# A change to a kernel

A Trainium2 kernel in raw Bass. Each change is traced through the code before it is run; then its result is given, and at the end why.

## The inputs

From the reference program:

~~~python
D_MODEL = 1024
BATCH = 1
SEQ = 512
DEPTH = 2
GRID_W = 64
CTX_LEN = 256
N_AB = (DEPTH + 1) // 2
N_C = DEPTH // 2
A_HEADS = 8
A_KV_HEADS = 2
A_HEAD_DIM = 64
A_WIDTH = A_HEADS * A_HEAD_DIM
A_KV_WIDTH = A_KV_HEADS * A_HEAD_DIM
WINDOW = 128
Q_BLOCK = WINDOW
ROPE_BASE = 10000.0
B_WIDTH = D_MODEL // 2
CONV_W = 3
AB_IN_WIDTH = 2 * A_WIDTH + 2 * A_KV_WIDTH + 4 * B_WIDTH
AB_OUT_WIDTH = A_WIDTH + B_WIDTH
C_HEADS = 8
C_KEY_DIM = 128
C_VAL_DIM = D_MODEL // C_HEADS
C_F_WIDTH = C_HEADS * C_KEY_DIM
C_I_WIDTH = C_HEADS * C_VAL_DIM
C_IN_WIDTH = 3 * C_F_WIDTH + 2 * C_I_WIDTH
CHUNK = 32
DEEPNORM_ALPHA = (2 * DEPTH) ** 0.25
DEEPNORM_BETA = (8 * DEPTH) ** -0.25
LN_EPS = 1e-5
RMS_EPS = 1e-6
HEAD_DIM = 64
N_ATTN_HEADS = 8
N_KV_GROUPS = 2
GQA_RATIO = N_ATTN_HEADS // N_KV_GROUPS
ATTN_WIDTH = N_ATTN_HEADS * HEAD_DIM
N_MLP_GROUPS = 8
MLP_WIDTH = N_MLP_GROUPS * HEAD_DIM
MIX_WIDTH = ATTN_WIDTH + MLP_WIDTH
KV_WIDTH = N_KV_GROUPS * HEAD_DIM
N_BRANCH = 3
def setup_inputs(seed=0):
    out = dict(first_inputs(seed))
    for name, value in second_inputs(seed + 1).items():
        if name != "x":
            out[name + "_2"] = value
    return out
def setup_inputs(seed=0):
    import zlib
    import numpy as np
    out = dict(_drawn_inputs(seed))
    spreads = {}
    factors = {'ctx': 4.593,
     'sink_ab': 64.0,
     'gnorm_c': 8.0,
     'cmp_b1_2': 3.194,
     'gmlp_ln_g_2': 4.847,
     'gmlp_ln_b_2': 24.143,
     'conv_b_2': 2.672,
     'ple_norm_g_2': 7.341,
     'cmp_b2_2': 2.941}
    for name, (base, spread) in spreads.items():
        noise = np.random.default_rng([zlib.crc32(name.encode()), seed]).standard_normal(out[name].shape)
        drawn = base * np.exp(spread * noise) if base else spread * noise
        out[name] = __import__('jax').numpy.asarray(drawn.astype(out[name].dtype))
    for name, factor in factors.items():
        out[name] = (out[name] * factor).astype(out[name].dtype)
    return out
~~~

## The kernel

This version passes the check below. Parts that the changes do not touch are left out, as marked.

~~~python
import numpy as np
from contextlib import ExitStack
import concourse.bass as bass
from concourse import mybir
P = 128
D = 1024
L = 512
LC = 256
T = L + LC
KT = D // P
HD = 64
NH = 8
NT4 = 4
# ... lines 14 to 17 left out
FT = FF // P
# ... lines 19 to 25 stand in the diff
LN_EPS = 1e-5
RMS_EPS = 1e-6
NEG = -1e30
ASCALE = HD ** -0.5
KSCALE = P ** -0.5
SEG_ADA = [("ada0", 12), ("ada1", 12)]
# ... lines 32 to 35 left out
    at, out = 0, {}
# ... lines 37 to 40 left out
U0, NU0 = first_units(SEG_ADA)
U1, NU1 = first_units(SEG_AB)
UC, NUC = first_units(SEG_C)
# ... lines 44 to 47 left out
    at, out = 0, {}
# ... lines 49 to 52 left out
V1, NV1 = columns([("c", 8), ("cc", 8), ("b_ada0", 24), ("b_ada1", 24), ("ln_g0", 8), ("ln_b0", 8), ("ln_g1", 8),
                   ("ln_b1", 8), ("conv", 12), ("gnorm", 1)])
# ... lines 55 to 57 left out
CF, NCF = columns([("ident", P), ("ones", P), ("r1", P), ("r2", P), ("reset", L), ("one", LC), ("eps", 2)])
CG, NCG = columns([("tri", P), ("cos2", L), ("sin2", L), ("cosc", 64), ("sinc", 64), ("fold", 64)])
CA, NCA = columns([("cos1", L), ("sin1", L)])
CB, NCB = columns([("ident", P), ("up", P), ("low", P), ("cmp", NB * 32), ("scan", 2 * 8 * P)])
class Sems:
    def __init__(self, nc, es, tag):
        def sem(name):
            return es.enter_context(nc.semaphore(f"{name}_{tag}"))
        self.load = sem("load")
        self.load2 = sem("load2")
        self.store = sem("store")
        self.act_step = sem("act_step")
        self.dve_step = sem("dve_step")
        self.pe_tile = sem("pe_tile")
        self.act_out = sem("act_out")
        self.dve_out = sem("dve_out")
# ... lines 74 to 76 left out
        self.normed = sem("normed")
        self.flipped = sem("flipped")
        self.used = sem("used")
        self.copied = sem("copied")
        self.mixed = sem("mixed")
        self.squares = sem("squares")
        self.sums = sem("sums")
        self.ready = sem("ready")
# ... lines 85 to 93 left out
        self.summed = sem("summed")
# ... lines 95 to 108 left out
        self.res_scaled = sem("res_scaled")
        self.res_next = sem("res_next")
        self.rms_root = sem("rms_root")
# ... lines 112 to 119 stand in the diff
        self.turned = sem("turned")
        self.layer_var = sem("layer_var")
        self.layer_root = sem("layer_root")
        self.operand = sem("operand")
# ... lines 124 to 126 left out
        self.kept = sem("kept")
# ... lines 128 to 134 stand in the diff
    O = mybir.AluOpType
    AX = mybir.AxisListType.X
    es = ExitStack()
    with es:
# ... lines 139 to 141 left out
        cf = sb("cf", NCF)
        cb = sb("cb", NCB, bf16)
        v1 = sb("v1", NV1)
        mod = sb("mod", 2 * 48)
        cond = sb("cond", 32)
        psb = es.enter_context(nc.psum_tensor("ps", [P, 8 * 512], f32))
        X = xb_[:, :].rearrange("p (k t) -> p k t", k=KT)
        PS = psb[:, :].rearrange("p (b n) -> p b n", b=8)
# ... lines 150 to 157 left out
        def modv(l, part, who, j):
            c = l * 48 + (part * 8 + j) * 2 + who
            return mod[:, c:c + 1]
        ident, ones = const("ident"), const("ones")
        class Carve:
            def __init__(self, at, memory):
                self.at, self.memory = at, memory
            def __call__(self, n):
# ... lines 166 to 168 left out
                return self.memory[:, a:a + n]
        sets = [Sems(nc, es, "a"), Sems(nc, es, "b")]
# ... lines 171 to 200 stand in the diff
                self.arrived, self.hi, self.split = arrived, hi, split
            def raw(self, n):
                return self.raws[n % RAW]
            def high(self, n):
                return self.highs[n % SLOTS]
            def low(self, n):
# ... lines 207 to 216 stand in the diff
                    self.fetch(sp, src, n)
            def split_high(self, act, n, free=None):
                act.wait_ge(self.arrived[n % RAW], 16 * (n // RAW + 1))
                if free:
                    act.wait_ge(*free)
                nc.scalar.activation(self.high(n), self.raw(n), A.Copy).then_inc(self.hi, 1)
            def split_low(self, eng, n, by_pool=False):
                eng.wait_ge(self.hi, n + 1)
                (nc.gpsimd if by_pool else nc.vector).tensor_tensor(self.low(n), self.raw(n), self.high(n).bitcast(f32), O.subtract)\
                    .then_inc(self.split, 1)
# ... lines 227 to 232 left out
        class SplitTiles:
            def __init__(self, S, src, high, low):
# ... lines 235 to 359 stand in the diff
        x_high, x_low = shsb("x_high", KT * T, f32r), shsb("x_low", KT * T, f32r)
        xh = [x_high[:, k * T:(k + 1) * T] for k in range(KT)]
        xl = [x_low[:, k * T:(k + 1) * T] for k in range(KT)]
# ... lines 363 to 369 left out
        def absb(name, cols, dt=f32):
            return ab.enter_context(nc.sbuf_tensor(name, [P, cols], dt))
        ab_raw, ab_high, ab_low = absb("ab_raw", UNIT), absb("ab_high", UNIT, f32r), absb("ab_low", UNIT, f32r)
        ab_stream = SplitStream([place_raw[:, :], ab_raw[:, :]], [place_high[:, :], ab_high[:, :]],
                                [place_low[:, :], ab_low[:, :]], w_arrived[0:2], w_hi, w_split)
        arena1 = absb("arena1", 19300)
# ... lines 376 to 379 left out
        yin_at = c.at
        yin = c(KT * T).rearrange("p (j t) -> p j t", j=KT)
        ca = c(NCA)
        esink = c(16)
        nsink = esink[:, 0:8]
        ab_mark = c.at
        UP = T + 4
# ... lines 387 to 400 stand in the diff
                     + [("xb", j) for j in range(1, 4)] + [("cg", j) for j in range(4)]
# ... lines 402 to 413 left out
            with nc.Block() as block:
# ... lines 415 to 427 stand in the diff
                        if i >= 4:
                            old = tiles[i - 4]
                            pe.wait_ge(S.dve_out if old[0] in by_dve else S.act_out, count(old))
# ... lines 431 to 441 left out
                        if t[0] == "v":
                            for m in range(6):
                                ts = slice(m * P, (m + 1) * P)
                                for k in range(KT):
                                    last = product3(ps[:, ts], xh[k][:, ts], xl[k][:, ts], wh[:, k, :], wl[:, k, :],
                                                    k == 0, k == KT - 1)
# ... lines 448 to 462 stand in the diff
                            u = n // 2 + 1
                            ab_stream.split_high(act, u0 + u, (S.pe_tile, unit_done[u - SLOTS]) if u >= SLOTS else None)
# ... lines 465 to 472 left out
                def _(dve):
                    steps = [0]
                    def link(ins):
                        steps[0] += 1
                        ins.then_inc(S.dve_step, 1)
                        dve.wait_ge(S.dve_step, steps[0])
# ... lines 479 to 499 left out
                    def rotate(j):
# ... lines 501 to 503 left out
                            .then_inc(S.dve_out, 1)
# ... lines 505 to 516 stand in the diff
                                link(nc.vector.memset(upad, 0.0))
                        elif kind == "cg":
# ... lines 519 to 521 left out
        def stage_ab_attention():
# ... lines 523 to 534 left out
            for n in range(NQ):
                loc = list(range(max(0, n - 1), min(NB - 1, n + 1) + 1)) if n < NB else []
                for rp in range(2):
                    G = 2 * n + rp
# ... lines 539 to 559 left out
            with nc.Block() as block:
                @block.sync
                def _(sp):
                    sp.sem_clear(N.range)
# ... lines 564 to 628 left out
                def _(act):
# ... lines 630 to 646 left out
                    def copy(u):
                        G, part, cs, ks = units[u]
                        w = len(cs) * len(ks) * P
                        if u >= 2:
# ... lines 651 to 653 left out
                            else:
                                act.wait_ge(S.used, middles)
                        for g in range(2):
# ... lines 657 to 662 stand in the diff
                            if s in last_of:
# ... lines 664 to 669 stand in the diff
                    def link(ins):
                        steps[0] += 1
                        ins.then_inc(S.dve_step, 1)
                        dve.wait_ge(S.dve_step, steps[0])
# ... lines 674 to 725 left out
                    for s in range(NU_ + LAG + 1):
# ... lines 727 to 734 left out
                        if s > LAG:
# ... lines 736 to 742 stand in the diff
            sq, total = c(KT * L).rearrange("p (k t) -> p k t", k=KT), c(L)
            assert c.at <= yin_at
            c = Carve(ab_mark, arena1)
            ring = [c(UNIT) for _ in range(3)]
# ... lines 747 to 757 left out
            with nc.Block() as block:
                @block.sync
                def _(sp):
                    def unit(u):
                        if u >= 3:
                            sp.wait_ge(S.used, u - 2)
                        sp.dma_start(ring[u % 3], d["w1"][U0["ada1"] + u]).then_inc(w_arrived[2 + u % 3], 16)
# ... lines 765 to 787 left out
                def _(pool):
                    done = [0]
                    def add(out, a, b):
# ... lines 791 to 793 left out
                        nc.gpsimd.tensor_tensor(out, a, b, O.add).then_inc(S.pooled, 1)
                    def gather(who, k):
                        out = total[:, 0:(L, LC)[who]]
# ... lines 797 to 806 stand in the diff
                        pool.wait_ge(S.squares, k + 2)
                        add(sq[:, k, :], sq[:, k, :], sq[:, k + 1, :])
                    pool.wait_ge(S.sums, 1)
# ... lines 810 to 820 stand in the diff
                    for k in range(0, KT, 2):
                        low(1, k)
                @block.tensor
                def _(pe):
                    def tile(i):
                        u, cols, ts = u0 + i // 2, slice((i % 2) * P, (i % 2 + 1) * P), spans[i // KT]
                        if i >= 4:
                            pe.wait_ge(S.dve_out, i - 3)
# ... lines 829 to 839 stand in the diff
                        if u == 0:
                            pe.wait_ge(S.act_step, 1)
# ... lines 842 to 849 left out
                    def flip(b):
                        pe.wait_ge(S.act_out, b + 1)
                        if b == 4:
                            pe.wait_ge(S.ready, 2)
                        for j in range(4):
                            last = nc.tensor.matmul(PS[:, 7, 8 * b + 2 * j:8 * b + 2 * j + 2],
# ... lines 856 to 875 stand in the diff
# ... lines 876 to 892 left out
                def _(act):
# ... lines 894 to 900 left out
                    def squares(who):
                        if who:
                            act.wait_ge(S.sums, 2)
                        for k in range(KT):
                            act.wait_ge(S.layer_var, KT * who + k + 1)
                            nc.scalar.activation(sq[:, k, 0:(L, LC)[who]], X[:, k, spans[who]], A.Square)\
                                .then_inc(S.squares, 1)
                    def root(who):
# ... lines 909 to 916 stand in the diff
                    act.wait_ge(S.ready, 1)
                    nc.scalar.activation(cond_[:, :, 0:2], v1[:, 0:16].rearrange("p (w k) -> p k w", w=2), A.Silu)\
                        .then_inc(S.act_step, 1)
# ... lines 920 to 929 left out
                    split(u0 + 6)
# ... lines 931 to 944 stand in the diff
                    turn(4)
# ... lines 946 to 953 stand in the diff
                    steps = [0]
                    def link(ins):
                        steps[0] += 1
                        ins.then_inc(S.dve_step, 1)
                        dve.wait_ge(S.dve_step, steps[0])
# ... lines 959 to 964 left out
                    def low(n):
                        ab_stream.split_low(dve, n)
# ... lines 967 to 1017 left out
                    for k in range(KT):
# ... lines 1019 to 1040 stand in the diff
        def stage_out1():
            S, N = stage_sems()
            u0 = UC["c_out"]
            yt = [v[:, 0:L] for v in xh], [v[:, 0:L] for v in xl]
            tiles_in = SplitTiles(S, [yh[:, k, :] for k in range(KT)], *yt)
            with nc.Block() as block:
                @block.sync
# ... lines 1048 to 1056 stand in the diff
                        nc.scalar.activation(X[:, k, 0:L], X[:, k, 0:L], A.Identity, bias=vec1("ln_b0", k),
                                             scale=vec1("ln_g0", k)).then_inc(S.res_scaled, 1)
# ... lines 1059 to 1087 left out
        def stage_layer_norm(l, W, sq, tmp, start=None):
# ... lines 1089 to 1092 left out
            with nc.Block() as block:
                @block.sync
                def _(sp):
                    sp.sem_clear(N.range)
                    if start:
                        sp.wait_ge(S.load, start(sp, S))
# ... lines 1099 to 1124 left out
                def _(dve):
# ... lines 1126 to 1132 left out
                    dve.wait_ge(S.dve_step, 1)
                    dve.wait_ge(S.squares, KT)
# ... lines 1135 to 1141 stand in the diff
        ab.close()
        hgrn = ExitStack()
        def csb(name, cols, dt=f32):
            return hgrn.enter_context(nc.sbuf_tensor(name, [P, cols], dt))
# ... lines 1146 to 1190 left out
                def _(sp):
                    sp.sem_clear(N.range)
                    c_stream.load(sp, src_c, RAW, UC["c_out"] + 2 + RAW)
                @block.gpsimd
                def _(pool):
                    for n in range(SLOTS, UC["c_out"] + 2):
                        c_stream.split_low(pool, n, by_pool=True)
# ... lines 1198 to 1200 left out
                    def link(ins):
                        steps[0] += 1
                        ins.then_inc(S.dve_step, 1)
                        dve.wait_ge(S.dve_step, steps[0])
# ... lines 1205 to 1349 left out
                    def link(ins):
                        steps[0] += 1
                        ins.then_inc(S.act_step, 1)
                        act.wait_ge(S.act_step, steps[0])
                    def high(units):
                        for n in units:
                            m = n - SLOTS
                            c_stream.split_high(act, n, (S.pe_tile, 10 * (m // 10) + UNIT_DONE[m % 10]))
# ... lines 1358 to 1588 left out
        rows = c(NR2)
# ... lines 1590 to 1595 left out
        sq = c(KT * L).rearrange("p (k t) -> p k t", k=KT)
# ... lines 1597 to 1633 left out
            def high(self, n):
                s = (self.count(n) - 1) % SLOTS
                return w_high[:, s * UNIT:(s + 1) * UNIT]
            def low(self, n):
                s = (self.count(n) - 1) % SLOTS
                return w_low[:, s * UNIT:(s + 1) * UNIT]
            def fetch(self, sp, n):
                sp.dma_start(self.raw(n), d["w2"][n // NU2, ORDER2[n % NU2], :, :]).then_inc(w_arrived[n % RAW], 16)
            def start(self, sp):
                sp.sem_clear(w_range)
                for n in range(RAW):
                    self.fetch(sp, n)
# ... lines 1646 to 1653 left out
            def arrived(self, eng, n):
                eng.wait_ge(w_arrived[n % RAW], 16 * (n // RAW + 1))
# ... lines 1656 to 1671 left out
        raw, high, low = stream2.raw, stream2.high, stream2.low
        split_low = stream2.split_low
        def split_high(act, S, a, n):
            stream2.split_high(act, n, S.pe_tile, n - SLOTS - a + 1)
# ... lines 1676 to 1730 left out
                    def _(sp):
                        sp.sem_clear(N.range)
                        stream2.load(sp, base + 2, base + 16)
# ... lines 1734 to 1755 left out
                        def unit(name):
                            n = base + unit_of[name]
                            return [v.rearrange("p (k n) -> p k n", k=KT) for v in (stream2.high(n), stream2.low(n))]
# ... lines 1759 to 1892 left out
                            last = nc.tensor.matmul(sc[:, n, :, :, :].rearrange("p g r k -> p (g r) k"), constb("ident"), m, start=False, stop=(n % 2 == 1))
# ... lines 1894 to 1900 left out
                                last = nc.tensor.transpose(flat("turn")[:, (2 * n + g) * P:(2 * n + g + 1) * P],
                                                           e[:, n, g, :], ident)
# ... lines 1903 to 1981 left out
                        def link(ins):
                            steps[0] += 1
                            ins.then_inc(S.dve_step, 1)
                            dve.wait_ge(S.dve_step, steps[0])
                        def low(n):
                            stream2.split_low(dve, base + n)
# ... lines 1988 to 2146 left out
                    def _(sp):
                        sp.sem_clear(N.range)
# ... lines 2149 to 2247 left out
                        def link(ins):
                            steps[0] += 1
                            ins.then_inc(S.dve_step, 1)
                            dve.wait_ge(S.dve_step, steps[0])
# ... lines 2252 to 2629 left out
                        def link(ins):
                            steps[0] += 1
                            ins.then_inc(S.dve_step, 1)
                            dve.wait_ge(S.dve_step, steps[0])
# ... lines 2634 to 2655 left out
                        def join(m, s):
                            finished(f"dn{8 + m}{'AB'[s]}")
                            v = fbuf[:, 2 * m:2 * m + 2, halves[s]]
                            nc.vector.tensor_tensor(v, v, half_bank(s, m), O.add).then_inc(S.joined, 1)
# ... lines 2660 to 2769 left out
        S, N = stage_sems()
        with nc.Block() as block:
            @block.sync
            def _(sp):
                sp.dma_start(d["out"], X[:, :, 0:L]).then_inc(S.store, 16)
                sp.wait_ge(S.store, 16)
# ... lines 2776 to 2825 left out
    ca = np.concatenate([np.tile(np.cos(ang), (2, 1)), np.tile(np.sin(ang), (2, 1))], axis=1).astype(np.float32)
# ... lines 2827 to 2865 left out
    parts = np.split(w, 5, axis=1)
# ... lines 2867 to 2876 left out
        q, kc, vc, ks, vs, kw, vw, zg, zu, zv = np.split(
            w, np.cumsum([512, 128, 128, 128, 128, 128, 128, 24, 512]), axis=1)
# ... lines 2879 to 2926 left out
~~~

## The check

Each version is built for the chip and then run in the instruction-level simulator with its race detector on. The run must end, and the outputs must be finite and agree with the reference within bounds. A version can fail by a data race, a semaphore race, a deadlock, NaN or inf, wrong values, a read of memory that it has not written, or a refusal by the build. The simulator fills memory that was never written with NaN and refuses most reads of bytes that still belong to an earlier tile. The race detector takes semaphore waits and drains, with what follows from them, as order. Queue order serves between TensorE's matmuls and transposes, except in the row-tile case below; on another engine it does not order a compute instruction's write after an earlier compute instruction's read, whatever the distance. It also counts as data races, when nothing orders them, two engines on one PSUM bank and 32-partition quadrant, reads included; two matmuls from different row tiles of one tiling mode into one bank and quadrant; and two Pool instructions in which different Q7 cores both read or both write the same 16 partitions, the cores being counted from each operand's start partition. A wait on an engine's compute instruction covers its earlier compute instructions. Most reads of SBUF or PSUM bytes last written under another tensor's name are refused, padding included.

## Change 1, to the kernel above

~~~diff
--- before.py
+++ after.py
@@ -19,7 +19,7 @@
 NCMP = 31
 UNIT = 2048
 HALF = UNIT // 2
-RING0 = 8
+RING0 = 12
 RAW = 2
 SLOTS = 2
 ALPHA = 4 ** 0.25
@@ -112,8 +112,6 @@
         self.rms_step = sem("rms_step")
         self.rms_scaled = sem("rms_scaled")
         self.rms_high = sem("rms_high")
-        self.rms_odd = sem("rms_odd")
-        self.rms_even = sem("rms_even")
         self.blocks = sem("blocks")
         self.gate_split = sem("gate_split")
         self.rtok = sem("rtok")
@@ -128,7 +126,7 @@
         self.joined = sem("joined")
         self.pooled = sem("pooled")
         self.range = range(self.load.num, self.pooled.num + 1)
-        assert len(self.range) == 64
+        assert len(self.range) == 62
 def program(nc, d):
     f32, f32r, bf16 = mybir.dt.float32, mybir.dt.float32r, mybir.dt.bfloat16
     A = mybir.ActivationFunctionType
@@ -171,30 +169,16 @@
         w_arrived = [es.enter_context(nc.semaphore(f"w_arrived{i}")) for i in range(RING0)]
         w_hi = es.enter_context(nc.semaphore("w_hi"))
         w_split = es.enter_context(nc.semaphore("w_split"))
+        x_arrived = [es.enter_context(nc.semaphore(f"x_arrived{i}")) for i in range(4)]
         c_hi = es.enter_context(nc.semaphore("c_hi"))
         c_split = es.enter_context(nc.semaphore("c_split"))
         w_used = es.enter_context(nc.semaphore("w_used"))
         w_range = range(w_arrived[0].num, w_used.num + 1)
-        assert len(w_range) == RING0 + 5
+        assert len(w_range) == RING0 + 9
         turn = [0]
         def stage_sems():
             turn[0] += 1
             return sets[turn[0] % 2], sets[(turn[0] + 1) % 2]
-        class Ring:
-            def __init__(self, memory, slots, total, first):
-                self.memory, self.slots, self.total, self.first = memory, slots, total, first
-            def unit(self, n):
-                return self.memory[:, (n % self.slots) * UNIT:(n % self.slots + 1) * UNIT]
-            def start(self, sp):
-                sp.sem_clear(w_range)
-                for n in range(self.slots):
-                    sp.dma_start(self.unit(n), d["w1"][self.first + n]).then_inc(w_arrived[n], 16)
-            def issue(self, sp, a, b, tile_done, per_unit=1):
-                for n in range(a + self.slots, min(b + self.slots, self.total)):
-                    sp.wait_ge(tile_done, (n - self.slots - a + 1) * per_unit)
-                    sp.dma_start(self.unit(n), d["w1"][self.first + n]).then_inc(w_arrived[n % self.slots], 16)
-            def arrived(self, pe, n):
-                pe.wait_ge(w_arrived[n % self.slots], 16 * (n // self.slots + 1))
         class SplitStream:
             def __init__(self, raws, highs, lows, arrived, hi, split):
                 self.raws, self.highs, self.lows = raws, highs, lows
@@ -207,10 +191,6 @@
                 return self.lows[n % SLOTS]
             def fetch(self, sp, src, n):
                 sp.dma_start(self.raw(n), src(n)).then_inc(self.arrived[n % RAW], 16)
-            def start(self, sp, src):
-                sp.sem_clear(w_range)
-                for n in range(RAW):
-                    self.fetch(sp, src, n)
             def load(self, sp, src, a, b):
                 for n in range(a, b):
                     sp.wait_ge(self.split, n - RAW + 1)
@@ -235,125 +215,18 @@
                 self.S, self.src, self.high, self.low = S, src, high, low
             def split_high(self, act, k):
                 nc.scalar.activation(self.high[k], self.src[k], A.Copy).then_inc(self.S.rms_high, 1)
-            def split_low(self, eng, which, k):
-                if k >= 0 and k % 2 == which:
-                    eng.wait_ge(self.S.rms_high, k + 1)
-                    (nc.vector if which else nc.gpsimd).tensor_tensor(
-                        self.low[k], self.src[k], self.high[k].bitcast(f32), O.subtract)\
-                        .then_inc(self.S.rms_odd if which else self.S.rms_even, 1)
+            def split_low(self, dve, k):
+                dve.wait_ge(self.S.rms_high, k + 1)
+                nc.vector.tensor_tensor(self.low[k], self.src[k], self.high[k].bitcast(f32), O.subtract)\
+                    .then_inc(self.S.operand, 1)
             def on_act(self, act):
-                for k in range(KT):
+                for k in range(len(self.src)):
                     self.split_high(act, k)
             def on_dve(self, dve):
-                for k in range(KT):
-                    self.split_low(dve, 1, k)
-            def on_pool(self, pool):
-                for k in range(KT):
-                    self.split_low(pool, 0, k)
+                for k in range(len(self.src)):
+                    self.split_low(dve, k)
             def tile(self, pe, k):
-                if k % 2:
-                    pe.wait_ge(self.S.rms_odd, k // 2 + 1)
-                else:
-                    pe.wait_ge(self.S.rms_even, k // 2 + 1)
-        ada = ExitStack()
-        ada_ring = Ring(ada.enter_context(nc.sbuf_tensor("ada_ring", [P, RING0 * UNIT], f32)), RING0, 12, 0)
-        arena0 = ada.enter_context(nc.sbuf_tensor("arena0", [P, 24 * P], f32))
-        padded = ada.enter_context(nc.sbuf_tensor("padded", [P, KT * 32], f32))
-        picks = ada.enter_context(nc.sbuf_tensor("picks", [P, 2], f32))
-        raw_cb = ada.enter_context(nc.sbuf_tensor("raw_cb", [P, NCB], f32))
-        cond_pad = padded[:, :].rearrange("p (k x) -> p k x", k=KT)
-        def stage_load():
-            S, N = stage_sems()
-            with nc.Block() as block:
-                @block.sync
-                def _(sp):
-                    sp.sem_clear(N.range)
-                    sp.dma_start(v1[:, :], d["v1"]).then_inc(S.load, 16)
-                    sp.dma_start(cf[:, :], d["cf"]).then_inc(S.load, 16)
-                    ada_ring.start(sp)
-                    sp.wait_ge(S.load, 32)
-                @block.scalar
-                def _(act):
-                    act.wait_ge(S.load, 32)
-                    act.wait_ge(S.ready, 1)
-                    nc.scalar.activation(cond_pad[:, :, 0:2], v1[:, 0:16].rearrange("p (w k) -> p k w", w=2), A.Silu)\
-                        .then_inc(S.act_out, 1)
-                @block.vector
-                def _(dve):
-                    nc.vector.memset(padded[:, :], 0.0).then_inc(S.ready, 1)
-                    dve.wait_ge(S.load, 32)
-                    nc.vector.tensor_reduce(picks[:, :], ident.rearrange("p (g x) -> p x g", g=4)[:, 0:2, :], AX, O.add)\
-                        .then_inc(S.dve_out, 1)
-        def stage_mod():
-            S, N = stage_sems()
-            rowsT = arena0[:, 0:24 * P]
-            with nc.Block() as block:
-                @block.sync
-                def _(sp):
-                    sp.sem_clear(N.range)
-                    ada_ring.issue(sp, 0, 12, S.pe_tile)
-                    sp.dma_start(X[:, :, 0:L], d["xT"]).then_inc(S.load, 16)
-                    sp.dma_start(X[:, :, L:T], d["ctxT"]).then_inc(S.load, 16)
-                    sp.dma_start(raw_cb[:, :], d["cb"]).then_inc(S.load2, 16)
-                    sp.wait_ge(S.load, 32)
-                @block.tensor
-                def _(pe):
-                    def flip(b):
-                        pe.wait_ge(S.act_out, b + 1)
-                        for j in range(4 * b, 4 * b + 4):
-                            last = nc.tensor.matmul(PS[:, 6, 2 * j:2 * j + 2], rowsT[:, j * P:(j + 1) * P],
-                                                    picks[:, :], start=True, stop=True)
-                        last.then_inc(S.flipped, 1)
-                    for u in range(12):
-                        ada_ring.arrived(pe, u)
-                        w = ada_ring.unit(u).rearrange("p (k n) -> p k n", k=KT)
-                        for k in range(KT):
-                            g = slice(32 * (k % 4), 32 * (k % 4) + 32)
-                            last = nc.tensor.matmul(PS[g, u // 2, (u % 2) * 256:(u % 2 + 1) * 256],
-                                                    cond_pad[:, k, :], w[:, k, :], start=(k < 4), stop=(k >= 4))
-                        last.then_inc(S.pe_tile, 1)
-                        if u % 2 and u > 1:
-                            flip(u // 2 - 1)
-                    flip(5)
-                @block.scalar
-                def _(act):
-                    for b in range(6):
-                        act.wait_ge(S.pe_tile, 2 * b + 2)
-                        nc.scalar.activation(rowsT[:, b * 512:(b + 1) * 512], PS[:, b, :], A.Copy)\
-                            .then_inc(S.act_out, 1)
-                @block.vector
-                def _(dve):
-                    b = v1[:, V1["b_ada0"][0]:V1["b_ada0"][1]]
-                    m = mod[:, 0:48]
-                    dve.wait_ge(S.flipped, 6)
-                    nc.vector.tensor_tensor(m.rearrange("p (j w) -> p j w", w=2),
-                                            PS[:, 6, 0:48].rearrange("p (j w) -> p j w", w=2),
-                                            b.unsqueeze(2).to_broadcast([P, 24, 2]), O.add).then_inc(S.dve_step, 1)
-                    dve.wait_ge(S.dve_step, 1)
-                    nc.vector.tensor_scalar(m[:, 16:32], m[:, 16:32], 1.0, None, O.add)
-                    dve.wait_ge(S.load2, 16)
-                    nc.vector.tensor_copy(cb[:, :], raw_cb[:, :]).then_inc(S.dve_out, 1)
-        stage_load()
-        stage_mod()
-        ada.close()
-        def stage_modulate(dst, start):
-            S, N = stage_sems()
-            with nc.Block() as block:
-                @block.sync
-                def _(sp):
-                    sp.sem_clear(N.range)
-                    start(sp)
-                @block.vector
-                def _(dve):
-                    for k in range(KT):
-                        for who, (a, b) in enumerate(((0, L), (L, T))):
-                            nc.vector.tensor_scalar(dst[:, k, a:b], X[:, k, a:b], modv(0, 1, who, k),
-                                                    modv(0, 0, who, k), O.mult, O.add).then_inc(S.dve_out, 1)
-                @block.scalar
-                def _(act):
-                    for k in range(KT):
-                        act.wait_ge(S.dve_out, 2 * k + 2)
-                        nc.scalar.mul(X[:, k, :], X[:, k, :], ALPHA)
+                pe.wait_ge(self.S.operand, k + 1)
         shared = ExitStack()
         def shsb(name, cols, dt=f32):
             return shared.enter_context(nc.sbuf_tensor(name, [P, cols], dt))
@@ -387,14 +260,130 @@
         upad = c(NT4 * UP).rearrange("p (j t) -> p j t", j=NT4)
         yc = c(NT4 * UP).rearrange("p (j t) -> p j t", j=NT4)
         xbt = yc[:, :, 0:T]
+        raw_cb = arena1[:, ab_mark:ab_mark + NCB]
         def src_ab(n):
             return d["w1"][NU0 + (n if n < NU1 else n - 4)]
         C_ORDER = [4, 5, 0, 3, 2, 8, 9, 1, 6, 7]
         def src_c(n):
             return d["wc"][10 * (n // 10) + C_ORDER[n % 10] if n < UC["c_out"] else n]
+        def stage_start():
+            S, N = stage_sems()
+            c = Carve(0, arena1)
+            ring = [c(UNIT) for _ in range(2)]
+            assert c.at <= yin_at
+            c = Carve(ab_mark, arena1)
+            ring += [c(UNIT) for _ in range(3)]
+            padded_, picks_ = c(KT * 32), c(2)
+            cond_ = padded_.rearrange("p (k x) -> p k x", k=KT)
+            rows = [ca[:, 0:512], ca[:, 512:1024]]
+            arrived = w_arrived[7:12]
+            chunks = [slice(2 * i, 2 * i + 2) for i in range(4)]
+            tiles_in = SplitTiles(S, [yin[:, k, :] for k in range(KT)], xh, xl)
+            with nc.Block() as block:
+                @block.sync
+                def _(sp):
+                    def unit(u):
+                        if u >= 5:
+                            sp.wait_ge(S.used, u - 4)
+                        sp.dma_start(ring[u % 5], d["w1"][U0["ada0"] + u]).then_inc(arrived[u % 5], 16)
+                    sp.sem_clear(N.range)
+                    sp.sem_clear(w_range)
+                    sp.dma_start(v1[:, :], d["v1"]).then_inc(S.load, 16)
+                    sp.dma_start(cf[:, :], d["cf"]).then_inc(S.load2, 16)
+                    for u in range(8):
+                        unit(u)
+                    ab_stream.fetch(sp, src_ab, 0)
+                    for i, ks in enumerate(chunks):
+                        sp.dma_start(X[:, ks, 0:L], d["xT"][:, ks, :]).then_inc(x_arrived[i], 16)
+                        sp.dma_start(X[:, ks, L:T], d["ctxT"][:, ks, :]).then_inc(x_arrived[i], 16)
+                    for u in range(8, 12):
+                        unit(u)
+                    ab_stream.fetch(sp, src_ab, 1)
+                    sp.wait_ge(S.load, 16)
+                    sp.wait_ge(S.load2, 16)
+                @block.tensor
+                def _(pe):
+                    def flip(b):
+                        pe.wait_ge(S.act_out, b + 1)
+                        for j in range(4):
+                            last = nc.tensor.matmul(PS[:, 6 + b // 4, 8 * b + 2 * j:8 * b + 2 * j + 2],
+                                                    rows[b % 2][:, j * P:(j + 1) * P], picks_, start=True, stop=True)
+                        last.then_inc(S.flipped, 1)
+                    for u in range(12):
+                        pe.wait_ge(arrived[u % 5], 16 * (u // 5 + 1))
+                        if u == 0:
+                            pe.wait_ge(S.act_step, 1)
+                        w = ring[u % 5].rearrange("p (k n) -> p k n", k=KT)
+                        for k in range(KT):
+                            g = slice(32 * (k % 4), 32 * (k % 4) + 32)
+                            last = nc.tensor.matmul(PS[g, u // 2, (u % 2) * 256:(u % 2 + 1) * 256],
+                                                    cond_[:, k, :], w[:, k, :], start=(k < 4), stop=(k >= 4))
+                        last.then_inc(S.used, 1)
+                        if u == 2:
+                            pe.wait_ge(S.ready, 2)
+                        if u % 2 == 0 and 2 <= u < 8:
+                            flip(u // 2 - 1)
+                        if u == 7:
+                            flip(3)
+                    flip(4)
+                    flip(5)
+                @block.scalar
+                def _(act):
+                    def turn(b):
+                        act.wait_ge(S.used, 2 * b + 2)
+                        if b >= 2:
+                            act.wait_ge(S.flipped, b - 1)
+                        nc.scalar.activation(rows[b % 2], PS[:, b, :], A.Copy).then_inc(S.act_out, 1)
+                    act.wait_ge(S.load, 16)
+                    act.wait_ge(S.ready, 1)
+                    nc.scalar.activation(cond_[:, :, 0:2], v1[:, 0:16].rearrange("p (w k) -> p k w", w=2), A.Silu)\
+                        .then_inc(S.act_step, 1)
+                    for b in range(4):
+                        turn(b)
+                    ab_stream.split_high(act, 0)
+                    for k in range(KT):
+                        act.wait_ge(S.dve_out, 2 * k + 2)
+                        tiles_in.split_high(act, k)
+                        if k == 5:
+                            turn(4)
+                    for k in range(KT):
+                        nc.scalar.mul(X[:, k, :], X[:, k, :], ALPHA)
+                        if k == 3:
+                            turn(5)
+                @block.vector
+                def _(dve):
+                    steps = [0]
+                    def link(ins):
+                        steps[0] += 1
+                        ins.then_inc(S.dve_step, 1)
+                        dve.wait_ge(S.dve_step, steps[0])
+                    def modulation(parts, bank, b):
+                        v = slice(16 * parts[0], 16 * parts[-1] + 16)
+                        bias = v1[:, V1["b_ada0"][0] + 8 * parts[0]:V1["b_ada0"][0] + 8 * parts[-1] + 8]
+                        dve.wait_ge(S.flipped, b)
+                        link(nc.vector.tensor_tensor(mod[:, v].rearrange("p (j w) -> p j w", w=2),
+                                                     PS[:, bank, v].rearrange("p (j w) -> p j w", w=2),
+                                                     bias.unsqueeze(2).to_broadcast([P, 8 * len(parts), 2]), O.add))
+                    nc.vector.memset(padded_, 0.0).then_inc(S.ready, 1)
+                    dve.wait_ge(S.load2, 16)
+                    nc.vector.tensor_reduce(picks_, ident.rearrange("p (g x) -> p x g", g=4)[:, 0:2, :], AX, O.add)\
+                        .then_inc(S.ready, 1)
+                    dve.wait_ge(S.load, 16)
+                    modulation((0, 1), 6, 4)
+                    link(nc.vector.tensor_scalar(mod[:, 16:32], mod[:, 16:32], 1.0, None, O.add))
+                    ab_stream.split_low(dve, 0)
+                    for k in range(KT + 1):
+                        if k < KT:
+                            if k % 2 == 0:
+                                dve.wait_ge(x_arrived[k // 2], 32)
+                            for who, (a, b) in enumerate(((0, L), (L, T))):
+                                nc.vector.tensor_scalar(yin[:, k, a:b], X[:, k, a:b], modv(0, 1, who, k),
+                                                        modv(0, 0, who, k), O.mult, O.add).then_inc(S.dve_out, 1)
+                        if k:
+                            tiles_in.split_low(dve, k - 1)
+                    modulation((2,), 7, 6)
         def stage_ab_in():
             S, N = stage_sems()
-            tiles_in = SplitTiles(S, [yin[:, k, :] for k in range(KT)], xh, xl)
             u0 = U1["ab_in"]
             tiles = ([("q", j) for j in range(4)] + [("k", 0), ("v", 0), ("ga", 0), ("r", 0), ("ga", 1), ("r", 1),
                      ("ga", 2), ("r", 2), ("ga", 3), ("r", 3), ("xb", 0), ("r", 4)]
@@ -415,13 +404,12 @@
                 @block.sync
                 def _(sp):
                     sp.sem_clear(N.range)
+                    ab_stream.load(sp, src_ab, RAW, RAW + 1)
                     sp.dma_start(ca, d["ca"]).then_inc(S.load, 16)
                     sp.dma_start(nsink, d["sink"]).then_inc(S.load, 16)
-                    ab_stream.load(sp, src_ab, RAW, 13 + RAW + 1)
+                    sp.dma_start(raw_cb, d["cb"]).then_inc(S.load2, 16)
+                    ab_stream.load(sp, src_ab, RAW + 1, 13 + RAW + 1)
                     sp.wait_ge(S.load, 32)
-                @block.gpsimd
-                def _(pool):
-                    tiles_in.on_pool(pool)
                 @block.tensor
                 def _(pe):
                     for i, t in enumerate(tiles):
@@ -448,15 +436,11 @@
                         else:
                             for a, b in ((0, L), (L, T)):
                                 for k in range(KT):
-                                    if i + a == 0:
-                                        tiles_in.tile(pe, k)
                                     last = product3(ps[:, a:b], wh[:, k, :], wl[:, k, :], xh[k][:, a:b],
                                                     xl[k][:, a:b], k == 0, k == KT - 1)
                         last.then_inc(S.pe_tile, 1)
                 @block.scalar
                 def _(act):
-                    ab_stream.split_high(act, u0)
-                    tiles_in.on_act(act)
                     for i, (kind, j) in enumerate(tiles):
                         n = weight_tile.get((kind, j), 1)
                         if n % 2 == 0:
@@ -505,12 +489,13 @@
                         link(nc.vector.tensor_tensor(x, x, cos1, O.mult))
                         dve.wait_ge(S.dve_out, count(("r", j)))
                         link(nc.vector.tensor_tensor(x, x, part, O.add))
-                    ab_stream.split_low(dve, u0)
-                    tiles_in.on_dve(dve)
-                    dve.wait_ge(S.load, 32)
                     for i, (kind, j) in enumerate(tiles):
                         if weight_tile.get((kind, j), 1) % 2 == 0:
                             ab_stream.split_low(dve, u0 + weight_tile[(kind, j)] // 2 + 1)
+                        if i == 2:
+                            dve.wait_ge(S.load2, 16)
+                            link(nc.vector.tensor_copy(cb[:, :], raw_cb))
+                            dve.wait_ge(S.load, 32)
                         if kind == "r":
                             rotate(j)
                             if j == NT4:
@@ -657,6 +642,8 @@
                             act.wait_ge(S.flipped, 2 * u + g + 1)
                             nc.scalar.activation(pt[u % 2][:, g, 0:w], PS[:, 4 + g, 0:w], A.Copy)\
                                 .then_inc(S.copied, 1)
+                    for k in range(NT4, KT):
+                        nc.scalar.activation(xh[k], yin[:, k, :], A.Copy).then_inc(S.rms_high, 1)
                     for s in range(NU_ + LAG):
                         if s < NU_:
                             exps(s)
@@ -664,6 +651,11 @@
                                 joint(last_of.index(s))
                         if s >= LAG:
                             copy(s - LAG)
+                @block.gpsimd
+                def _(pool):
+                    for k in range(NT4, KT):
+                        pool.wait_ge(S.rms_high, k - NT4 + 1)
+                        nc.gpsimd.tensor_tensor(xl[k], yin[:, k, :], xh[k].bitcast(f32), O.subtract)
                 @block.vector
                 def _(dve):
                     steps = [0]
@@ -736,7 +728,8 @@
                             out(s - LAG - 1)
         def stage_mid():
             S, N = stage_sems()
-            tiles_in = SplitTiles(S, [yin[:, k, :] for k in range(KT)], xh, xl)
+            tiles_in = SplitTiles(S, [yin[:, k, :] for k in range(NT4)], xh, xl)
+            ORDER = [4, 5, 6, 7, 0, 1, 2, 3]
             modulated = yin
             u0, u_end = U1["ab_out"], U1["ab_out"] + 8
             c = Carve(0, arena1)
@@ -797,10 +790,9 @@
                         pool.wait_ge(S.dve_out, KT * who + k + 1)
                         add(out, X[:, 0, spans[who]] if k == 1 else out, X[:, k, spans[who]])
                     def low(who, k):
-                        pool.wait_ge(S.rms_high, KT * (who + 1) + k + 1)
+                        pool.wait_ge(S.rms_high, NT4 + KT * who + k + 1)
                         nc.gpsimd.tensor_tensor(xl[k][:, spans[who]], modulated[:, k, spans[who]],
                                                 xh[k][:, spans[who]].bitcast(f32), O.subtract)
-                    tiles_in.on_pool(pool)
                     for k in range(1, KT):
                         gather(0, k)
                     for k in range(0, KT, 2):
@@ -810,11 +802,7 @@
                     for k in range(1, 6):
                         gather(1, k)
                     pool.wait_ge(S.pe_tile, KT)
-                    for k in range(4):
-                        low(0, k)
-                    for k in range(6, KT):
-                        gather(1, k)
-                    for k in range(4, KT):
+                    for k in range(KT):
                         low(0, k)
                     for n in range(2):
                         c_stream.split_low(pool, n, by_pool=True)
@@ -829,11 +817,11 @@
                         ab_stream.ready(pe, u)
                         wh, wl = [w.rearrange("p (k n) -> p k n", k=KT)[:, :, cols]
                                   for w in (ab_stream.high(u), ab_stream.low(u))]
-                        for k in range(KT):
-                            if i == 0:
+                        for k in ORDER:
+                            if i == 0 and k < NT4:
                                 tiles_in.tile(pe, k)
                             last = product3(bank(i), wh[:, k, :], wl[:, k, :], xh[k][:, ts], xl[k][:, ts],
-                                            k == 0, k == KT - 1)
+                                            k == ORDER[0], k == ORDER[-1])
                         last.then_inc(S.pe_tile, 1)
                     def unit(u):
                         pe.wait_ge(w_arrived[2 + u % 3], 16 * (u // 3 + 1))
@@ -856,20 +844,22 @@
                                                     rows[b % 2][:, j * P:(j + 1) * P], picks_, start=True, stop=True)
                         last.then_inc(S.flipped, 1)
                     def mean(who):
-                        pe.wait_ge(S.pooled, (7, 18)[who])
                         if who:
+                            pe.wait_ge(S.joined, 1)
                             pe.wait_ge(S.layer_root, 1)
+                        else:
+                            pe.wait_ge(S.pooled, 7)
                         nc.tensor.matmul(stat(who), ones, total[:, 0:(L, LC)[who]], start=True, stop=True)\
                             .then_inc(S.sums, 1)
                     def variance(who):
                         pe.wait_ge(S.layer_var, KT * (who + 1))
-                        for k in range(0, KT, 1 if who else 2):
+                        for k in range(0, KT, 2):
                             if who:
-                                pe.wait_ge(S.squares, KT + k + 1)
+                                pe.wait_ge(S.summed, k // 2 + 1)
                             else:
                                 pe.wait_ge(S.pooled, 7 + k // 2 + 1)
                             last = nc.tensor.matmul(stat(who), ones, sq[:, k, 0:(L, LC)[who]], start=(k == 0),
-                                                    stop=(k == (KT - 1 if who else KT - 2)))
+                                                    stop=(k == KT - 2))
                         last.then_inc(S.sums, 1)
                     for i in range(2 * KT):
                         tile(i)
@@ -909,8 +899,18 @@
                         act.wait_ge(S.sums, 2 * who + 2)
                         nc.scalar.activation(rstd[:, spans[who]], stat(who), A.Sqrt, bias=const("eps")[:, 0:1],
                                              scale=1.0 / D).then_inc(S.layer_root, 1)
+                    def modulate(who, k):
+                        act.wait_ge(S.normed, KT * who + k + 1)
+                        nc.scalar.activation(modulated[:, k, spans[who]], X[:, k, spans[who]], A.Identity,
+                                             bias=offset[:, k, who:who + 1], scale=factor[:, k, who:who + 1])\
+                            .then_inc(S.res_scaled, 1)
                     def high(who, k):
-                        act.wait_ge(S.res_scaled, KT * who + k + 1)
+                        if who == 0:
+                            act.wait_ge(S.res_scaled, k + 1)
+                        elif k % 2:
+                            act.wait_ge(S.res_next, k // 2 + 1)
+                        else:
+                            act.wait_ge(S.res_scaled, KT + k // 2 + 1)
                         nc.scalar.activation(xh[k][:, spans[who]], modulated[:, k, spans[who]], A.Copy)\
                             .then_inc(S.rms_high, 1)
                     tiles_in.on_act(act)
@@ -931,14 +931,10 @@
                     root(0)
                     split(u0 + 7)
                     act.wait_ge(S.ready, 3)
-                    act.wait_ge(S.rms_odd, KT // 2)
-                    act.wait_ge(S.rms_even, KT // 2)
+                    act.wait_ge(S.operand, NT4)
                     for k in range(KT + 1):
                         if k < KT:
-                            act.wait_ge(S.normed, k + 1)
-                            nc.scalar.activation(modulated[:, k, 0:L], X[:, k, 0:L], A.Identity,
-                                                 bias=offset[:, k, 0:1], scale=factor[:, k, 0:1])\
-                                .then_inc(S.res_scaled, 1)
+                            modulate(0, k)
                         if k:
                             high(0, k - 1)
                     squares(1)
@@ -946,8 +942,12 @@
                     for n in range(2):
                         c_stream.split_high(act, n, (S.pe_tile, 2 * KT))
                     root(1)
-                    for k in range(KT):
+                    modulate(1, 0)
+                    for k in range(0, KT, 2):
+                        if k + 2 < KT:
+                            modulate(1, k + 2)
                         high(1, k)
+                        high(1, k + 1)
                     turn(5)
                 @block.vector
                 def _(dve):
@@ -1019,22 +1019,31 @@
                         norm(0, k)
                         if k == 3:
                             join(12)
-                    for i in range(13, 16):
-                        join(i)
+                    join(13)
+                    join(14)
+                    dve.wait_ge(S.pooled, 16)
+                    link(nc.vector.tensor_tensor(total[:, 0:LC], total[:, 0:LC], X[:, 6, L:T], O.add))
+                    join(15)
+                    dve.wait_ge(S.dve_out, 16)
+                    nc.vector.tensor_tensor(total[:, 0:LC], total[:, 0:LC], X[:, 7, L:T], O.add).then_inc(S.joined, 1)
                     centre(1)
+                    for k in range(0, KT, 2):
+                        dve.wait_ge(S.squares, KT + k + 2)
+                        nc.vector.tensor_tensor(sq[:, k, 0:LC], sq[:, k, 0:LC], sq[:, k + 1, 0:LC], O.add)\
+                            .then_inc(S.summed, 1)
                     inverse(1)
                     dve.wait_ge(S.normed, KT)
                     for k in range(KT + 2):
                         if k < KT:
                             norm(1, k)
-                        if 1 <= k <= KT:
+                        if k >= 2 and k % 2 == 0:
                             j = k - 1
                             dve.wait_ge(S.normed, KT + j + 1)
                             nc.vector.tensor_scalar(modulated[:, j, L:T], X[:, j, L:T], factor[:, j, 1:2],
-                                                    offset[:, j, 1:2], O.mult, O.add).then_inc(S.res_scaled, 1)
-                        if k >= 2 and k % 2:
+                                                    offset[:, j, 1:2], O.mult, O.add).then_inc(S.res_next, 1)
+                        if k >= 3 and k % 2:
                             j = k - 2
-                            dve.wait_ge(S.rms_high, 2 * KT + j + 1)
+                            dve.wait_ge(S.rms_high, NT4 + KT + j + 1)
                             nc.vector.tensor_tensor(xl[j][:, L:T], modulated[:, j, L:T], xh[j][:, L:T].bitcast(f32),
                                                     O.subtract)
                     modulation((2,), 6)
@@ -1048,9 +1057,6 @@
                 def _(sp):
                     sp.sem_clear(N.range)
                     c_stream.load(sp, src_c, u0 + 2 + RAW, NUC)
-                @block.gpsimd
-                def _(pool):
-                    tiles_in.on_pool(pool)
                 @block.scalar
                 def _(act):
                     def residual(k):
@@ -1135,7 +1141,7 @@
                     for k in range(KT):
                         nc.vector.tensor_tensor(X[:, k, 0:W], X[:, k, 0:W], tmp[:, 0:W], O.mult)\
                             .then_inc(S.normed, 1)
-        stage_modulate(yin, lambda sp: ab_stream.start(sp, src_ab))
+        stage_start()
         stage_ab_in()
         stage_ab_attention()
         stage_mid()
~~~

### Trace

1. Hunks in order.
- RING0 goes 8→12. `rms_odd`/`rms_even` go, and `x_arrived` (4) comes.
- Ring and `SplitStream.start` go. `SplitTiles` puts all lows on VectorE and counts them on `operand`.
- stage_load, stage_mod and stage_modulate become `stage_start`, with ring, padded and rows carved in arena1, PSUM banks 0–7, and yin, xh, xl.
- stage_ab_in drops its input split and loads `raw_cb` at `ab_mark`.
- Attention gains splits of yin tiles 4–7 on ScalarE and Pool.
- stage_mid: tiles_in is 4 long, ORDER is new, and the last two context gathers, the square pairs and alternate modulations move between engines.
- out1 drops `on_pool`.

2. Counts. 64−2=62 matches the assert. `w_range` holds 12+2+4+2+1=21, which is RING0+9. Two sets make 124, and with 21 that is 145, plus any hidden ones, under the 256 on the core, of which some are reserved.

3. `sem_clear(w_range)` now shares a block with waits on it. Can PE pass `arrived[0]` ≥ 16 before the clear? `arrived` is `w_arrived[7:12]`; the DMA that raises it follows the clear on the same queue, and the first stage starts from zero (set S there is also never cleared). Later, u=5 raises slot 0 only after `S.used` ≥ 1, behind PE's first wait. `x_arrived` waits for both DMAs, 32. `load` and `load2` are separate, so 16 is unambiguous. The increments needed all follow the clear.

4. stage_start, PE and ScalarE. u=0: waits 16 and `act_step` 1; the Silu followed the memset through `ready` 1. Picks: `ready` 2 at u=2. turn(0) waits `used` 2, and flip(0) runs at u=2. turn(2) rewrites rows[0] after `flipped` 1. turn(3) needs `used` 8, given by u=7 just before flip(3). flip(0..3) write bank 6; VectorE reads it after `flipped` 4, when flips 4 and 5 go to bank 7, read after `flipped` 6. Quadrant groups start once each (k<4) and close at k≥4. A later `start` in the same bank clears bits, not data, as the Trainium skill says under PSUM, and the earlier group is complete.

5. stage_start, deadlock. VectorE at k modulates k, then waits `rms_high` k for low(k−1); ScalarE gives it after `dve_out` 2k, which is already raised. turn(4) after k=5 needs `flipped` 3, and `used` 10, which rests on units 8 and 9; those wait for `used` 4 and 5. flip(5) needs turn(5), which needs `used` 12 and `flipped` 4. No cycle. `nc.scalar.mul(X...)` follows `dve_out` 16, so every modulation read of X is finished.

6. Space. Two units are 4096 columns, below yin by assert. At `ab_mark`, three units plus 256+2 make 6402, against 6176 for upad and yc. stage_mid already carves 6144 there and more in left-out lines. yin's offset is left out, so no exact total is available.

7. stage_ab_in. Unit 2 waits `w_split` ≥ 1, raised by low(0) in the previous block. ca replaces rows after the block edge. Does `memset(upad)` meet `raw_cb`? The copy to cb is linked at i=2, and the memset comes with tile ("r",4), i=15. `load` 32 is waited at i=2, before the first printed rotate at i=7. Other writers of those bytes are left out.

8. Attention. ScalarE raises `rms_high` 1..4 for k=4..7, and Pool waits k−3. xh and xl were last read by PE in an earlier block. Where yin tiles 4–7 are written is left out, as is any attention use of x_high, so nothing follows from those lines.

9. stage_mid counts. tiles_in raises `rms_high` to 4; `high(0,k)` makes 5..12 and `high(1,k)` 13..20. Pool's `NT4 + KT*who + k+1` and VectorE's `NT4 + KT + j + 1` agree. `modulate(1,·)` runs 0,2,4,6, so even k waits 8+k/2+1; `res_next` comes at j=1,3,5,7 and odd k waits k//2+1. The last VectorE low is at k=9, j=7. ScalarE overwrites yin after `operand` 4, and tiles 4–7 were read in the preceding stage. ORDER starts at 4 and stops at 3; PE waits `operand` for k<4 at i=0 only, which covers later tiles.

10. The moved gathers. Pool's `pooled` is 7 after gather(0), 11 after four square pairs, 16 after `gather(1,1..5)`. VectorE now does:
`join(13)`, `join(14)`, `dve.wait_ge(S.pooled, 16)`, then `link(... total[:, 0:LC], X[:, 6, L:T], O.add)`.
X[:, 6, L:T] is written by join(14), since tile i = 8+k. What orders that write before the read? `gather(1,5)` waits `dve_out` ≥ KT+5+1 = 14, which means joins 0..13. So `pooled` 16 covers join(13) and not join(14), whose increment is the 15th.

11. Could another line cover it? The `link` after the add waits only for the add. `join`'s body is left out, but the indexing of gather and PE's `wait_ge(S.dve_out, i - 3)` make it one `dve_out` per join. The twin add of X[:, 7] is preceded by its own `dve.wait_ge(S.dve_out, 16)`, which would be idle if join waited for itself. The first add has no `dve_out` 15. The Trainium skill's VectorE page says the DRAIN between instructions does not make a same-engine read after write safe, and the code elsewhere waits on `link` or `normed` for exactly such pairs. The write and read of X[:, 6, L:T] are therefore unordered on VectorE.

12. Rest of mid. The X7 add reads total after the linked X6 add. `mean(1)` waits `joined` 1. Each `summed` follows two squares, and variance reads even k after `summed` k//2+1. out1: eight lows on `operand`; the `on_dve` call is in left-out lines.

13. Weighing: one fault stands, the X6 add after join(14) with only `pooled` 16 between. It holds on every schedule, since no wait links the two. The clear in step 3 is the second risk, closed by DMA issue order. The doubt left is a hidden wait inside `join`. The expected failure is a data race on X in stage_mid.

Verdict before the run: it fails with a data race (chance of passing: 33 in 100).

### Result

The version failed with a data race.

~~~text
RaceCondition: Single-core race (core 0)
READ(x) without proper synchronization with prior op WRITE(x) which is DVE instruction #371, but this READ is only synchronized with DVE instructions through #370.
Prior Instruction I-4286 : DVE TensorScalarPtr wait:S[pe_tile_a]>=15 out=[dt.float32@x_set+5120:[[6144, 128], [1, 256]]] in=[dt.float32@ps_set+1024:[[4096, 128], [1, 256]], dt.float32@mod_set+45:[[96, 128], [1, 1]], dt.float32@x_set+5120:[[6144, 128], [1, 256]]] op0=AluOpType.mult reverse0=False op1=AluOpType.add reverse1=False apply_transpose=False is_tensor_scalar_addr=False is_scalar_tensor_tensor=True is_tensor_tensor_scan=False negate_second_output=False  update:S[dve_out_a]++1
Current Instruction I-4288 : DVE TensorTensor wait:S[pooled_a]>=16 out=[dt.float32@arena1_set+4096:[[19300, 128], [1, 256]]] in=[dt.float32@arena1_set+4096:[[19300, 128], [1, 256]], dt.float32@x_set+5120:[[6144, 128], [1, 256]]] op=AluOpType.add  update:S[dve_step_a]++1
~~~

## Trying a fix

Steps 10 and 11 found it. I-4286 is `join(14)`, which waits `pe_tile` 15 and writes X[:, 6, L:T] as instruction #371; I-4288 is the moved X6 add, whose `pooled` 16 reaches only #370. The read needs `dve_out` 15, the count `join(14)` raises.

~~~diff
--- before.py
+++ after.py
@@ -1023,4 +1023,5 @@
                     join(14)
                     dve.wait_ge(S.pooled, 16)
+                    dve.wait_ge(S.dve_out, 15)
                     link(nc.vector.tensor_tensor(total[:, 0:LC], total[:, 0:LC], X[:, 6, L:T], O.add))
                     join(15)
~~~

The new wait stands between `join(14)` and the add, so the write of X[:, 6, L:T] is complete before it is read. Only joins 0 to 14 are needed for count 15, all earlier on VectorE, so no deadlock follows. `join(15)` and its later wait for 16 keep their counts. The remaining risk is a second race in the moved splits or the left-out attention and arena lines, which the first message could have hidden. Chance of passing: 80 in 100.

The patched version passed the check.

The pass confirms that the wait for `dve_out` 15 closes the reported race and that no second fault stops this check; the patched version was not run on a chip. The patch cures the fault and keeps the change whole. It gives up only the freedom of the X6 add to start before `join(14)` completes, which the read needs anyway. Placing the add after `join(15)`, behind the existing wait for 16, would also do.

## Why change 1 failed

The deciding rule is in the message and in the Trainium skill's VectorE page: consecutive VectorE instructions do not make a read after write safe, and stale reads were measured. Before the change `gather(1, 6)` on Pool was protected by its own `pool.wait_ge(S.dve_out, KT * who + k + 1)`. Whether a chip would sum stale elements here is not shown: the measured pairs on that page are a `[P,1]` scalar operand and the tail of a tile, and this pair was run only in the simulator.

The trace in hindsight. The forecast was right, and for the right cause. Steps 10 and 11 decided it, and both hold. The message settles step 11's open doubt over the left-out body of `join`: no wait in it on itself orders the next read. The patched version's pass also settles, for the check, the clear in step 3 and what rested on left-out lines: the arena total in step 6, other users of the `raw_cb` bytes in step 7, yin's writers in step 8 and the `on_dve` call in step 12.

To carry over. When an operation moves from one engine to the engine that produces its input, carry its wait over unless another wait already covers the write: recount which producer instruction each remaining wait covers, since VectorE queue order does not order a read after the preceding write.
